# A change to a kernel

A Trainium2 kernel in raw Bass. Each change is traced through the code before it is run; then its result is given, and at the end why.

## The inputs

From the reference program:

~~~python
D_MODEL = 2048
BATCH = 1
SEQ = 256
DEPTH = 2
CHUNK = 64
N_META = 16
ROPE_THETA = 500000.0
NORM_EPS = 1e-5
N_A_LAYERS = DEPTH // 2
N_B_LAYERS = DEPTH - N_A_LAYERS
A_HEADS = 8
A_HEAD_DIM = D_MODEL // (2 * A_HEADS)
A_ROT = A_HEAD_DIM // 4
A_QBLOCK = 128
B_HEAD_DIM = 64
B_Q_HEADS = D_MODEL // B_HEAD_DIM
B_KV_HEADS = 4
B_GROUP = B_Q_HEADS // B_KV_HEADS
B_ROT = B_HEAD_DIM // 4
WINDOW = 128
WINDOW_CHUNKS = WINDOW // CHUNK
DEPTH_2 = 1
Q_BLOCK = 128
SB_HEAD_DIM = 128
SB_WIDTH = D_MODEL // 4
SB_HEADS = SB_WIDTH // SB_HEAD_DIM
FOX_HEAD_DIM = 128
FOX_WIDTH = D_MODEL // 4
FOX_HEADS = FOX_WIDTH // FOX_HEAD_DIM
RWKV_HEAD_DIM = 64
RWKV_WIDTH = D_MODEL // 2
RWKV_HEADS = RWKV_WIDTH // RWKV_HEAD_DIM
DECAY_LORA = 64
AAA_LORA = 64
GATE_LORA = 160
RWKV_IN = 3 * RWKV_WIDTH + DECAY_LORA + AAA_LORA + GATE_LORA
N_BRANCHES = 3
N_IN = 3 * SB_WIDTH + 3 * FOX_WIDTH + FOX_HEADS + RWKV_IN + N_BRANCHES * D_MODEL
D_FF = 4 * D_MODEL
RMS_EPS = 1e-6
def setup_inputs(seed=0):
    out = dict(first_inputs(seed))
    for name, value in second_inputs(seed + 1).items():
        if name != "x":
            out[name + "_2"] = value
    return out
def setup_inputs(seed=0):
    import zlib
    import numpy as np
    out = dict(_drawn_inputs(seed))
    spreads = {}
    factors = {'a_lambda_k2': 3.162,
     'a_subln': 4.431,
     'kv_norm': 8.0,
     'b_norm': 8.0,
     'b_sinks': 8.0,
     'rwkv_k_k_2': 51.884,
     'rwkv_ln_w_2': 2.737,
     'rwkv_ln_b_2': 25.241}
    for name, (base, spread) in spreads.items():
        noise = np.random.default_rng([zlib.crc32(name.encode()), seed]).standard_normal(out[name].shape)
        drawn = base * np.exp(spread * noise) if base else spread * noise
        out[name] = jnp.asarray(drawn.astype(out[name].dtype))
    for name, factor in factors.items():
        out[name] = (out[name] * factor).astype(out[name].dtype)
    return out
~~~

## The kernel

This version passes the check below. Parts that the changes do not touch are left out, as marked.

~~~python
from contextlib import ExitStack
import concourse.bass as bass
import numpy as np
from concourse import mybir
ALU = mybir.AluOpType
ACT = mybir.ActivationFunctionType
F32 = mybir.dt.float32
F32R = mybir.dt.float32r
AX = mybir.AxisListType
D = 2048
SEQ = 256
META = 16
NT = SEQ + META
KT = D // 128
CHUNK = 64
# ... lines 16 to 20 left out
RW_TILES = 8
# ... lines 22 to 27 left out
DECAY = float(np.exp(-0.5))
# ... lines 29 to 36 left out
    at, n = {}, 0
    for name, size in sizes:
        at[name] = (n, n + size)
        n += size
    return at, n
P_AT, P_N = columns([(g, KT) for g in ("a", "kv", "b", "fin", "mix_pre", "mix_post", "mlp_pre", "mlp_post")]
                    + [("lam", 4), ("subln", 2), ("sinks", 32), ("mu_wa", 1), ("mu_g", 2), ("bf", 1),
                       ("rw", 10 * RW_TILES)])
# ... lines 45 to 51 stand in the diff
class Steps:
    def __init__(self, sem, names):
        self.sem, self.per = sem, len(names)
# ... lines 55 to 57 left out
    def step(self, name):
        self.now += 1
        if self.at_[name] != self.now:
            raise ValueError(f"step {name} out of order, at {self.now}")
        self.now %= self.per
        return 1
    def at(self, name, i=0):
        return self.at_[name] + self.per * i
# ... lines 66 to 77 left out
def build(nc, w, x, params, consts, lora, rows, out, spill):
    with ExitStack() as ctx:
# ... lines 80 to 85 left out
        C = sb("C", [128, C_N])
# ... lines 87 to 89 left out
        og = sb("og", [128, KT, NT])
# ... lines 91 to 103 left out
        ps = ctx.enter_context(nc.psum_tensor("ps", [128, 8, 512], F32))
        def c(name, rows=128):
            a, b = C_AT[name]
            return C[0:rows, a:b]
# ... lines 108 to 127 left out
        def phase(name, **steps):
            return {e: Steps(sem(f"{name}_{e}"), s.split()) for e, s in steps.items()}
# ... lines 130 to 164 left out
        def token_tile(pe, q, ahead, k, accs, rh, rl, late=(), between=None):
            slot = q % 2
            high, low = (x[:, slot, :, :].rearrange("p (k c) n -> p k (c n)", k=4) for x in (wh, wl))
# ... lines 168 to 219 left out
        def opening_by_quarter(pe, phase_name, accs, rh, rl, n, split):
# ... lines 221 to 227 left out
            def low(t, kts):
# ... lines 229 to 249 left out
            low(0, range(12, KT)).then_inc(tile_done, 1)
            high(1, range(12, KT))
            low(1, range(12, KT)).then_inc(tile_done, 1)
# ... lines 253 to 269 left out
        def mm(o, lhsT, rhs, start=True, stop=True):
            return nc.tensor.matmul(o, lhsT, rhs, start=start, stop=stop)
# ... lines 272 to 334 left out
        class Factor:
# ... lines 336 to 348 left out
            def dve_col(self, eng):
# ... lines 350 to 352 left out
                nc.vector.tensor_scalar(self.col[:, 0:2], sums[:, 0:2], 1.0 / D, eps[:, self.eps_col:self.eps_col + 1],
                                        ALU.mult, ALU.add)\
                    .then_inc(V.sem, V.step("var"))
# ... lines 356 to 361 left out
                    .then_inc(V.sem, V.step("col"))
# ... lines 363 to 367 left out
                eng.wait_ge(self.V.sem, self.V.at("col"))
# ... lines 369 to 430 left out
                    .then_inc(V.sem, V.step("col"))
# ... lines 432 to 436 left out
                eng.wait_ge(self.V.sem, self.V.at("col"))
# ... lines 438 to 492 left out
        class Product:
# ... lines 494 to 507 left out
            def low(self, eng, t, quarters):
# ... lines 509 to 518 left out
            def ends_two(self, eng):
# ... lines 520 to 523 left out
                for t in range(2):
                    self.high(eng, t, range(3, 4))
                    self.low(eng, t, range(3, 4)).then_inc(tile_done, 1)
# ... lines 527 to 557 left out
            def blocks(self):
                return self.V, [self.V.at(f"t{t % 8}", t // 8) for t in range(16)]
# ... lines 560 to 603 left out
        A_COL, A_NS, A_QS = 30, 33, 48
# ... lines 605 to 649 left out
        def start_dve(dve):
# ... lines 651 to 678 left out
            for name, ready, o, i_ in (("a0", (A.sem, A.at("q1")), q[:, 0], q[:, 1]),
                                       ("a1", (A.sem, A.at("q3")), q[:, 2], q[:, 3]),
                                       ("a2", (V.sem, V.at("a1")), q[:, 0], q[:, 2]),
# ... lines 682 to 696 left out
            dve.wait_ge(factor_a.V.sem, factor_a.V.at("col"))
# ... lines 698 to 777 left out
        def attn_a_scores(pe, i, lower, upper):
# ... lines 779 to 794 left out
            if i:
                pe.wait_ge(V.sem, V.at("var", i - 1))
# ... lines 797 to 801 left out
                ins = nc.tensor.transpose(ps[0:META, 3, 128 * d:128 * d + 128], fa["vT"][:, d, 256:NT], c("ident"))
            ins\
                .then_inc(T.sem, T.step("vt"))
        def attn_a_act(act):
            A, T, V = SA["a"], SA["t"], SA["v"]
            for i in range(HEADS_A):
# ... lines 808 to 839 left out
                def e(n, rows, o, s):
                    nc.scalar.activation(o, s, ACT.Exp, bias=st[0:rows, A_NB + n:A_NB + n + 1],
                                         scale=st[0:rows, A_QS + n // 2:A_QS + n // 2 + 1],
# ... lines 843 to 851 left out
                nc.scalar.activation(fa["ga"][:, 0, :], ps[:, 0, 0:NT], ACT.Silu)\
                    .then_inc(A.sem, A.step("g0"))
# ... lines 854 to 872 left out
                act.wait_ge(V.sem, V.at("var", i))
# ... lines 874 to 877 left out
        def attn_a_dve(dve):
# ... lines 879 to 916 left out
            nc.vector.memset(ps[0:64, 4:6, 80:BLOCK1], NEG).then_inc(SN.sem, SN.step("low"))
            nc.vector.memset(ps[0:64, 4:6, BLOCK1 + 208:META_Q], NEG).then_inc(SN.sem, SN.step("high"))
            for i in range(HEADS_A):
# ... lines 920 to 976 left out
                nc.vector.tensor_scalar(fa["rstd"], ps[:, 2, 0:NT], 1.0 / 256, eps[:, 0:1], ALU.mult, ALU.add)\
                    .then_inc(V.sem, V.step("var"))
# ... lines 979 to 992 left out
                for d in range(2):
                    dve.wait_ge(V.sem, V.at(f"o{d}", i))
                    nc.vector.scalar_tensor_tensor(
                        out=og[:, 2 * i + d, :], in0=fa["o"][:, d, :], scalar=1.0 - LAMBDA_INIT,
                        in1=fa["ga"][:, d, :], op0=ALU.mult, op1=ALU.mult)\
                        .then_inc(V.sem, V.step(f"og{d}"))
# ... lines 999 to 1033 left out
        def kd_copy(eng_copy, steps, h, e):
            to = f2["kd"][64 * h:64 * h + 64].rearrange("p (a b) n -> p a b n", b=2)[:, :, e, :]
            of = f2["kv"][64 * e:64 * e + 64, 0:2, :]
            eng_copy(to[:, :, META:NT], of[:, :, 0:SEQ]).then_inc(steps.sem, steps.step(f"k{h}{e}"))
            eng_copy(to[:, :, 0:META], of[:, :, SEQ:NT]).then_inc(steps.sem, steps.step(f"m{h}{e}"))
# ... lines 1039 to 1112 left out
        def attn_b_pe(pe):
# ... lines 1114 to 1116 left out
            def quad(o, lhsT, rhs, start=True, stop=True):
                return nc.tensor.matmul(o, lhsT, rhs, start=start, stop=stop, skip_group_check=True)
# ... lines 1119 to 1217 left out
        def attn_b_dve(dve):
# ... lines 1219 to 1240 left out
            flat = ps[:, 4:7, :].rearrange("p a b -> p (a b)")
# ... lines 1242 to 1247 left out
            for s in range(STEPS_B):
# ... lines 1249 to 1282 left out
                nc.vector.tensor_tensor(f2["gb"][:, s % 2, :], ps[:, 1, 0:256], f2["rs"][:, 0:256], ALU.mult)\
# ... lines 1284 to 1288 left out
                nc.vector.tensor_tensor(og[:, s, 0:256], ps[:, 4 + s % 2, 0:256], f2["gb"][:, s % 2, :], ALU.mult)\
# ... lines 1290 to 1292 left out
        two = TwoNorms("two", ("fin", "mix_pre"), SEQ, b_out.blocks(),
                       carve([("pairs", 2 * PAIR), ("sq", 2, 2 * SEQ), ("sum", 2 * SEQ), ("gain", KT), ("col", 4), ("rs", SEQ)]))
        NCH = SEQ // CHUNK
# ... lines 1296 to 1302 stand in the diff
                    ("enc", 2, 256), ("t1", 2, 256), ("g", 2, 256), ("bon", 2, 256), ("S", 128), ("R", 128), ("U", 128),
                    ("M", 8, 64), ("lw", 2, 384), ("om", RW_TILES, 3)])
        fz = carve([("pair_y", KT * SEQ), ("z", 24, 256), ("vv", 8, 256), ("p", 4, 384), ("q", 4, 384), ("u", 4, 384),
                    ("fs", 4, 256), ("pad", 384), ("lw", 2, 384), ("om", RW_TILES, 3)])
# ... lines 1307 to 1309 left out
        tmp = {n: og[:, 2 * k:2 * k + 2, 0:256] for k, n in enumerate("r k v kk".split())}
        tmp.update({n: fr[n] for n in "a ec enc t1 g bon".split()})
        zs = C[:, C_AT["cos_a"][0]:C_AT["cos_a"][0] + 1024].rearrange("p (a b) -> p a b", a=4)
        H4 = range(4)
        ST = phase("attn_z",
                   a="va abs exp ln relu zm0 zm1 zm2 ew ya fabs fexp fln frelu " + " ".join(f"x{k}" for k in range(8)) + " vb yb",
                   t="z logw ya f wt yb",
                   v="sq_a l m0 m1 fb ya fl ncum fm0 fm1 fm2 sq_b mx0 mx1 nb rr " + " ".join(f"n{k}" for k in range(8)) + " wt yb")
        z, u = fz["z"], fz["u"]
        zq_a, zk_a, zv_a, zq_b, zk_b, zv_b = (z[:, 4 * k:4 * k + 4, :] for k in range(6))
        fsm = zs[0:SB_HEADS, 3, :]
# ... lines 1321 to 1424 left out
        def zz_act(act):
# ... lines 1426 to 1450 left out
            act.dma_start(fr["lw"], lora[:, 0:2, :]).then_inc(lora_in, 16)
# ... lines 1452 to 1496 left out
            nc.scalar.activation(f[0:4, 2, :], f[0:4, 2, :], ACT.Exp, scale=-1.0)\
# ... lines 1498 to 1501 left out
            nc.scalar.activation(f[0:4, 3, :], f[0:4, 0, :], ACT.Relu, scale=-1.0)\
                .then_inc(A.sem, A.step("frelu"))
            land(range(19, 20))
            S = SS["a"]
            act.wait_ge(SS["v"].sem, SS["v"].at("m0"))
            nc.scalar.activation(zs[0:64, 0, :], zs[0:64, 0, :], ACT.Tanh)\
                .then_inc(S.sem, S.step("tanh"))
# ... lines 1509 to 1514 stand in the diff
            act.wait_ge(V.sem, V.at("nb"))
            for h in H4:
                for k, s_ in enumerate((slice(0, 128), slice(128, 384))):
                    q = 4 * k + h
                    nc.scalar.activation(fz["p"][:, h, s_], ps[:, h, s_], ACT.Exp,
# ... lines 1520 to 1530 left out
        def zz_dve(dve):
            A, T, V, Q = ST["a"], ST["t"], ST["v"], SS["v"]
            flat = "p a b -> p (a b)"
            L, f = fz["p"], fz["fs"]
            old = og[:, 0, 0:256]
# ... lines 1536 to 1610 left out
            def landed(t):
                p_, q = (t - 27) // 3, (t - 27) % 3
                o = tmp["rkv"[q]][:, p_, 1:256]
# ... lines 1614 to 1624 left out
        lv = LEVELS[1:]
        ROUNDS = RW_TILES // 2
        NB = 2 * NCH
        SH = phase("rw_head", v="kk0 kk1", a="sqk nrm", t="kk")
        SLR = phase("low_rank", t="lora")["t"]
        SW = phase("rwkv",
# ... lines 1631 to 1642 stand in the diff
        SKN = phase("key_norm", v="max rec kkn")["v"]
        SMA = phase("merge_a", v="prod sum")["v"]
        SMB = phase("merge_b", v="prod sum")["v"]
        SY = phase("split_yc", a="h0 h1", v="l0 l1")
        Xv = {"M": (fr["M"], fr["cx"])}
        LAND = {5: ("r", 0), 6: ("k", 0), 7: ("v", 0), 8: ("r", 1), 9: ("k", 1), 10: ("v", 1)}
# ... lines 1649 to 1654 stand in the diff
            return (slice(0, 64), slice(64, 128))
        def bank(t):
            return 6 + t % 2 if t < 4 else 6 + (t - 5) % 2
# ... lines 1658 to 1729 left out
        def gate_out(act, i, t):
# ... lines 1731 to 1742 left out
            else:
# ... lines 1744 to 1749 left out
                nc.scalar.activation(tmp[z_][:, p_, :], acc, ACT.Copy,
                                     scale=om[:, 2 * i + 2 + p_, "rkv".index(z_):"rkv".index(z_) + 1])\
# ... lines 1752 to 1762 left out
        def land(dve, i, t):
# ... lines 1764 to 1766 left out
            o = tmp[z_][:, p_, 1:256]
# ... lines 1768 to 1779 left out
            nc.vector.tensor_tensor(xT[:, 4 * i + at:4 * i + at + 2, 0:256], t4[:, :, 0, :], t4[:, :, 1, :], ALU.add)\
                .then_inc(steps.sem, steps.step("sum"))
        def rwkv_pe(pe):
# ... lines 1783 to 1789 stand in the diff
                     for b in range(NCH) for p_ in range(2) for r in range(2)]
            def norm_kk(i):
                pe.wait_ge(HA.sem, HA.at("sqk", i))
                mm(ps[:, 3, :], c("hones"), fr["CA"].rearrange("p a b -> p (a b)"))\
                    .then_inc(HT.sem, HT.step("kk"))
# ... lines 1795 to 1807 stand in the diff
            low_rank(0)
            for i in range(ROUNDS):
                if i == 0:
# ... lines 1811 to 1816 left out
                for b, p_, k, r_, h_ in cells:
                    quad(ps[h_, p_, 128 * b:128 * b + 128], bx[r_, k, :], aq[r_, k, :])
                for b, p_, k, r_, h_ in cells:
                    quad(ps[h_, 2 + p_, 128 * b:128 * b + 128], cx[r_, k, :], aq[r_, k, :])
                pe.wait_ge(V.sem, V.at("rkk", i))
                for b, p_, k, r_, h_ in cells:
                    ins = quad(ps[h_, 4 + p_, 64 * b:64 * b + 64], aq[r_, k, 0:64], bx[r_, k, :])
                ins\
                    .then_inc(T.sem, T.step("grams"))
                for p_ in range(2):
                    ins = mm(ps[:, 4 + p_, 256:512], c("hones"), tmp["enc"][:, p_, :])
                ins\
                    .then_inc(T.sem, T.step("bon"))
                fill(pe, i, range(36, 42))
                pe.wait_ge(V.sem, V.at("ya1", i))
                for at, src in ((0, bx), (256, cx)):
# ... lines 1833 to 1839 stand in the diff
                ins\
                    .then_inc(T.sem, T.step("tr"))
                fill(pe, i, range(42, 48))
                for step, l in enumerate(lv):
                    pe.wait_ge(V.sem, V.at(f"M{l}", i))
                    if step:
                        pe.wait_ge(V.sem, V.at(f"X{lv[step - 1]}", i))
                    M = Xv["M"][step % 2]
                    for b, p_, k, r_, h_ in cells:
                        ins = quad(ps[r_, 4 + p_, 64 * b:64 * b + 64], M[h_, k, :], X[h_, k, :])
# ... lines 1850 to 1852 left out
                    pe.wait_ge(A.sem, A.at(f"t1_{l}", i))
                    pe.wait_ge(V.sem, V.at(f"Y{lv[step - 1]}" if step else "yb1", i))
                    for b in range(NCH):
                        own = cells[4 * b:4 * b + 4]
                        for b, p_, k, r_, h_ in own:
                            if l != lv[-1]:
                                quad(ps[h_, 4 + p_, 256 + 64 * b:320 + 64 * b], Y[r_, k, :], T1[r_, k, :])
# ... lines 1860 to 1864 left out
                pe.wait_ge(V.sem, V.at(f"Y{lv[-1]}", i))
                pe.wait_ge(A.sem, A.at("vT", i))
# ... lines 1867 to 1878 left out
                for n in range(NCH):
                    two, y_ = chunk[n], slice(64 * n, 64 * n + 64)
                    if n:
# ... lines 1882 to 1884 left out
                        ins\
                            .then_inc(T.sem, T.step(f"R{n}"))
                        for at, p_, k, r_, h_ in two:
                            quad(ps[r_, p_, y_], S[r_, at:at + 64], aq[r_, k, 64:128], start=False, stop=False)
                    fill(pe, i, range(68 + 4 * n, 70 + 4 * n))
                    pe.wait_ge(V.sem, V.at(f"R{n}", i))
                    for at, p_, k, r_, h_ in two:
                        ins = quad(ps[h_, 4 + p_, 64:128], Y[r_, k, :], fr["R"][r_, at:at + 64])
                    ins\
                        .then_inc(T.sem, T.step(f"U{n}"))
                    if n < NCH - 1:
                        for at, p_, k, r_, h_ in two:
                            quad(ps[r_, 2 + p_, 0:64], fr["cT"][h_, k, :], fr["vT"][h_, k, :], stop=False)
                    pe.wait_ge(A.sem, A.at(f"U{n}", i))
                    if n < NCH - 1:
                        for at, p_, k, r_, h_ in two:
                            quad(ps[r_, 2 + p_, 0:64], fr["bT"][h_, k, :], fr["U"][h_, at:at + 64], start=False)
                        ahead_r(n + 1)
                        ahead_y(n + 1)
                    for at, p_, k, r_, h_ in two:
                        ins = quad(ps[r_, p_, y_], fr["U"][h_, at:at + 64], fr["BQ"][h_, k, :], start=False)
# ... lines 1906 to 1916 stand in the diff
                pe.wait_ge(A.sem, A.at("sqy", i))
                mm(ps[:, 4, :], c("hones"), tmp["t1"].rearrange("p a b -> p (a b)"))\
                    .then_inc(T.sem, T.step("var"))
                fill(pe, i, range(88, 96))
        def rwkv_act(act):
            A, T, V, HA, HT, HV = SW["a"], SW["t"], SW["v"], SH["a"], SH["t"], SH["v"]
            flat = "p a b -> p (a b)"
            def decays(i):
                act.wait_ge(V.sem, V.at("cb", i))
                nc.scalar.activation(ps[:, 0, :], tmp["t1"].rearrange(flat), ACT.Exp, scale=-DECAY)\
# ... lines 1927 to 1934 stand in the diff
                nc.scalar.activation(ends, ends, ACT.Exp, scale=-DECAY)\
                    .then_inc(A.sem, A.step("end"))
            def head(i):
                act.wait_ge(HV.sem, HV.at("kk1", i))
                nc.scalar.activation(fr["CA"].rearrange("p (a n) t -> p a (n t)", a=2), tmp["kk"], ACT.Square)\
                    .then_inc(HA.sem, HA.step("sqk"))
                act.wait_ge(HT.sem, HT.at("kk", i))
                nc.scalar.activation(ps[:, 3, :], ps[:, 3, :], ACT.Sqrt)\
                    .then_inc(HA.sem, HA.step("nrm"))
            for i in range(ROUNDS):
                if i:
                    gate_out(act, i - 1, 14)
                act.wait_ge(SLR.sem, SLR.at("lora", i))
                for p_ in range(2):
                    w_ = ps[:, 0, 256 * p_:256 * p_ + 256]
# ... lines 1950 to 1956 stand in the diff
                    act.dma_start(fr["lw"], lora[:, 2 * i + 2:2 * i + 4, :]).then_inc(lora_in, 16)
                if i:
# ... lines 1959 to 1965 stand in the diff
                    head(0)
                    take(act, i, 1)
                decays(i)
# ... lines 1969 to 1971 left out
                nc.scalar.activation(in_pairs(fr["vT"]), ps[:, 2:4, 0:256], ACT.Copy)\
                    .then_inc(A.sem, A.step("vT"))
                nc.scalar.activation(in_pairs(fr["bT"]), ps[:, 0:2, 0:256], ACT.Copy, scale=-1.0)\
                    .then_inc(A.sem, A.step("bT"))
                nc.scalar.activation(in_pairs(fr["cT"]), ps[:, 0:2, 256:512], ACT.Copy)\
                    .then_inc(A.sem, A.step("cT"))
                take(act, i, 7)
                for k, l in enumerate(lv):
                    act.wait_ge(T.sem, T.at(f"T{l}", i))
                    nc.scalar.activation(tmp["enc"], ps[:, 4:6, 0:256], ACT.Copy)\
                        .then_inc(A.sem, A.step(f"t1_{l}"))
# ... lines 1983 to 1988 left out
                for n in range(NCH):
                    act.wait_ge(T.sem, T.at(f"U{n}", i))
                    nc.scalar.activation(fr["U"].rearrange("p (a b) -> p a b", a=2), ps[:, 4:6, 64:128], ACT.Copy)\
                        .then_inc(A.sem, A.step(f"U{n}"))
# ... lines 1993 to 1995 left out
                        take(act, i, 12)
                    if n == 3:
# ... lines 1998 to 2004 stand in the diff
                nc.scalar.activation(ps[:, 4, :], ps[:, 4, :], ACT.Sqrt, bias=eps[:, 2:3], scale=1.0 / 64)\
                    .then_inc(A.sem, A.step("root"))
            take(act, ROUNDS - 1, 14)
            take(act, ROUNDS - 1, 15)
            nc.scalar.activation(yh[:, 0:6, :], og[:, 8:14, 0:256], ACT.Copy)\
                .then_inc(SY["a"].sem, SY["a"].step("h0"))
            act.wait_ge(V.sem, V.at("gy", ROUNDS - 1))
            nc.scalar.activation(yh[:, 6:8, :], og[:, 14:16, 0:256], ACT.Copy)\
                .then_inc(SY["a"].sem, SY["a"].step("h1"))
        def rwkv_dve(dve):
            A, T, V, HA, HT, HV = SW["a"], SW["t"], SW["v"], SH["a"], SH["t"], SH["v"]
            aq, bx, cx, S = fr["aq"], fr["bx"], fr["cx"], fr["S"]
            flat = "p a b -> p (a b)"
            r, k, v, kk, ec, enc, t1 = (tmp[n] for n in "r k v kk ec enc t1".split())
            g, bon = tmp["g"], tmp["bon"]
            def mask(name):
                return c(name).unsqueeze(1).to_broadcast([128, NB, 64])
            def mask4(name):
                return c(name).unsqueeze(1).unsqueeze(1).to_broadcast([128, 2, NCH, 64])
            def blocks(x):
                return x.rearrange("p a (n t) -> p a n t", t=CHUNK)
            def of(x):
                return x.rearrange("p (a n) t -> p a n t", a=2)
            def pair(b_):
                return ps[:, b_, :].rearrange("p (a b) -> p a b", a=2)
            def head(i):
                for p_ in range(2):
                    nc.vector.tensor_scalar(kk[:, p_, :], k[:, p_, :], col(2 * i + p_, K_K), None, ALU.mult)\
                        .then_inc(HV.sem, HV.step(f"kk{p_}"))
            def key_norm(i):
                dve.wait_ge(HA.sem, HA.at("nrm", i))
                nc.vector.tensor_scalar(ps[:, 3, :], ps[:, 3, :], 1e-12, None, ALU.max)\
                    .then_inc(SKN.sem, SKN.step("max"))
                dve.wait_ge(SKN.sem, SKN.at("max", i))
                nc.vector.reciprocal(ps[:, 3, :], ps[:, 3, :])\
                    .then_inc(SKN.sem, SKN.step("rec"))
                dve.wait_ge(SKN.sem, SKN.at("rec", i))
                nc.vector.tensor_tensor(kk, kk, pair(3), ALU.mult)\
                    .then_inc(SKN.sem, SKN.step("kkn"))
# ... lines 2044 to 2046 left out
            for i in range(ROUNDS):
                dve.wait_ge(A.sem, A.at("w1", i))
                nc.vector.tensor_tensor_scan(ec.rearrange(flat), c("reset"), ps[:, 0, :], 0.0, ALU.mult, ALU.add)\
                    .then_inc(V.sem, V.step("cum"))
                dve.wait_ge(V.sem, V.at("cum", i))
                if i:
                    dve.wait_ge(V.sem, V.at("gy", i - 1))
                nc.vector.tensor_tensor(t1.rearrange(flat), ec.rearrange(flat), ps[:, 0, :], ALU.subtract)\
                    .then_inc(V.sem, V.step("cb"))
                if i:
                    merge(dve, i - 1, SMB, 2, "g15")
                if i == 0:
                    key_norm(0)
# ... lines 2060 to 2066 stand in the diff
                    .then_inc(V.sem, V.step("k2"))
                dve.wait_ge(A.sem, A.at("ea", i))
                dve.wait_ge(SKN.sem, SKN.at("kkn", i))
                nc.vector.tensor_tensor(of(aq[:, :, 0:64]), blocks(kk), blocks(pair(0)), ALU.mult)\
                    .then_inc(V.sem, V.step("a"))
                dve.wait_ge(A.sem, A.at("ec", i))
# ... lines 2073 to 2085 stand in the diff
                    nc.vector.tensor_scalar(ps[:, 5, 256 * p_:256 * p_ + 256], r[:, p_, :], col(2 * i + p_, R_K), None,
                                            ALU.mult)\
                        .then_inc(V.sem, V.step(f"rk{p_}"))
                dve.wait_ge(V.sem, V.at("rk1", i))
                nc.vector.tensor_tensor(enc, pair(5), k, ALU.mult)\
# ... lines 2091 to 2095 left out
                nc.vector.tensor_tensor(fr["LT"], lt[:, :, 0:64], mask("strict"), ALU.mult)\
                    .then_inc(V.sem, V.step("LT"))
                nc.vector.scalar_tensor_tensor(out=fr["BQ"], in0=lt[:, :, 64:128], scalar=-1.0, in1=mask("incl"),
                                               op0=ALU.mult, op1=ALU.mult)\
                    .then_inc(V.sem, V.step("BQ"))
                nc.vector.tensor_tensor(fr["CA"], cc[:, :, 0:64], mask("strict"), ALU.mult)\
                    .then_inc(V.sem, V.step("CA"))
                nc.vector.tensor_tensor(fr["CQ"], cc[:, :, 64:128], mask("incl"), ALU.mult)\
                    .then_inc(V.sem, V.step("CQ"))
                first_y = (lt[:, 0:4, 0:64], ps[:, 2, 256:512].rearrange("p (n t) -> p n t", t=CHUNK))
# ... lines 2106 to 2114 left out
                dve.wait_ge(T.sem, T.at("bon", i))
# ... lines 2116 to 2119 left out
                nc.vector.tensor_tensor(first_x, first_x, mask4("lev1t"), ALU.mult)\
# ... lines 2121 to 2124 left out
                nc.vector.tensor_tensor(fr["M"], fr["LT"], mask(f"lev{lv[0]}"), ALU.mult)\
                    .then_inc(V.sem, V.step(f"M{lv[0]}"))
                dve.wait_ge(T.sem, T.at("tr", i))
                dve.wait_ge(A.sem, A.at("vT", i))
                begin_y(1, "yb")
                nc.vector.tensor_tensor(cx, fr["LT"], mask(f"lev{lv[1]}"), ALU.mult)\
                    .then_inc(V.sem, V.step(f"M{lv[1]}"))
                land(dve, i, 6)
                for step, l in enumerate(lv):
# ... lines 2134 to 2141 left out
                    if step + 2 < len(lv):
                        nc.vector.tensor_tensor(Xv["M"][step % 2], fr["LT"], mask(f"lev{lv[step + 2]}"), ALU.mult)\
                            .then_inc(V.sem, V.step(f"M{lv[step + 2]}"))
                    if step != 1:
                        land(dve, i, {0: 7, 2: 8, 3: 9, 4: 10}[step])
                for n in range(NCH):
                    dve.wait_ge(T.sem, T.at(f"R{n}", i))
                    nc.vector.tensor_copy(fr["R"].rearrange("p (a b) -> p a b", a=2), ps[:, 4:6, 0:64])\
                        .then_inc(V.sem, V.step(f"R{n}"))
                    if n == NCH - 1:
                        break
                    dve.wait_ge(T.sem, T.at(f"y{n}", i))
                    end = ec[:, :, CHUNK * (n + 1) - 1:CHUNK * (n + 1)].to_broadcast([128, 2, 64])
                    S3 = S.rearrange("p (a b) -> p a b", a=2)
                    if n == 0:
                        nc.vector.tensor_tensor(S3, ps[:, 2:4, 0:64], end, ALU.mult)\
                            .then_inc(V.sem, V.step("P0"))
                    else:
                        nc.vector.tensor_tensor(ps[:, 2:4, 0:64], S3, ps[:, 2:4, 0:64], ALU.add)\
                            .then_inc(V.sem, V.step(f"S{n}"))
                        dve.wait_ge(V.sem, V.at(f"S{n}", i))
# ... lines 2163 to 2177 stand in the diff
                nc.vector.reciprocal(ps[:, 4, :], ps[:, 4, :])\
                    .then_inc(V.sem, V.step("grec"))
                dve.wait_ge(V.sem, V.at("grec", i))
                nc.vector.tensor_tensor(pair(5), enc, pair(4), ALU.mult)\
                    .then_inc(V.sem, V.step("gn"))
                dve.wait_ge(V.sem, V.at("gn", i))
                for p_ in range(2):
                    n_ = ps[:, 5, 256 * p_:256 * p_ + 256]
                    nc.vector.tensor_scalar(n_, n_, col(2 * i + p_, LN_W), col(2 * i + p_, LN_B), ALU.mult, ALU.add)\
                        .then_inc(V.sem, V.step(f"gl{p_}"))
                dve.wait_ge(V.sem, V.at("gl1", i))
                nc.vector.tensor_tensor(pair(5), pair(5), bon, ALU.add)\
                    .then_inc(V.sem, V.step("gb"))
                dve.wait_ge(V.sem, V.at("gb", i))
                nc.vector.tensor_tensor(og[:, 8 + 2 * i:10 + 2 * i, 0:256], pair(5), g, ALU.mult)\
                    .then_inc(V.sem, V.step("gy"))
            dve.wait_ge(SY["a"].sem, SY["a"].at("h0"))
            nc.vector.tensor_tensor(yl[:, 0:6, :], og[:, 8:14, 0:256], yh[:, 0:6, :].bitcast(F32), ALU.subtract)\
                .then_inc(SY["v"].sem, SY["v"].step("l0"))
            dve.wait_ge(SY["a"].sem, SY["a"].at("h1"))
            nc.vector.tensor_tensor(yl[:, 6:8, :], og[:, 14:16, 0:256], yh[:, 6:8, :].bitcast(F32), ALU.subtract)\
                .then_inc(SY["v"].sem, SY["v"].step("l1"))
            merge(dve, ROUNDS - 1, SMB, 2, "g15")
        class Pairs(Split):
            size = 2
            def __init__(self, name, src, pair, n):
                self.src, self.pair, self.n = src, pair, n
                s = phase(name, a=" ".join(f"h{k}" for k in range(8)), v=" ".join(f"l{k}" for k in range(8)))
                self.A, self.V = s["a"], s["v"]
        split_m = Pairs("split_m", xT, (hh, hl), SEQ)
        SGC = phase("gate_c", a=" ".join(f"g{t}" for t in range(10)))["a"]
        SM = phase("bc", v=" ".join(f"m{t} s{t}" for t in range(8)))["v"]
        def bc_pe(pe):
# ... lines 2211 to 2216 left out
            for t in range(8):
# ... lines 2218 to 2223 left out
                else:
                    pe.wait_ge(SW["v"].sem, SW["v"].at("gy", ROUNDS - 1))
# ... lines 2226 to 2328 left out
            pe.wait_ge(V.sem, V.at("col"))
            spread_column(pe, fx["col"], T)
            spin(1, c("ident"), 8)
        def mlp_opening(pe):
# ... lines 2333 to 2346 left out
            def low(k):
# ... lines 2348 to 2361 left out
            def third_rest(half):
                pe.wait_ge(lo_done, 2 * (first_ + 2) + half + 1)
# ... lines 2364 to 2386 left out
        def mix_act(act):
# ... lines 2388 to 2398 left out
                    act.wait_ge(V.sem, V.at("both"))
# ... lines 2400 to 2406 left out
            act.wait_ge(V.sem, V.at("var"))
# ... lines 2408 to 2423 left out
        def mix_dve(dve):
            A, T, V = SX["a"], SX["t"], SX["v"]
            a, b = (P_AT[g][0] for g in ("mix_post", "mlp_pre"))
            nc.vector.tensor_tensor(fx["both"], P[:, a:a + KT], P[:, b:b + KT], ALU.mult)\
                .then_inc(V.sem, V.step("both"))
# ... lines 2429 to 2439 left out
            nc.vector.tensor_scalar(fx["col"], sums, 1.0 / D, eps[:, 1:2], ALU.mult, ALU.add)\
                .then_inc(V.sem, V.step("var"))
            dve.wait_ge(A.sem, A.at("root"))
            nc.vector.reciprocal(fx["col"], fx["col"])\
                .then_inc(V.sem, V.step("col"))
# ... lines 2445 to 2503 left out
        def mlp_act(act):
# ... lines 2505 to 2548 left out
            act.wait_ge(SO["v"].sem, SO["v"].at("var"))
            nc.scalar.activation(fx["col"], fx["col"], ACT.Sqrt)\
                .then_inc(SO["a"].sem, SO["a"].step("root"))
        def mlp_dve(dve):
# ... lines 2553 to 2582 left out
            def mean():
                dve.wait_ge(SN2["t"].sem, SN2["t"].at("sum"))
                nc.vector.tensor_scalar(fx["mean"], sums, 1.0 / D, eps[:, 1:2], ALU.mult, ALU.add)\
                    .then_inc(N.sem, N.step("mean"))
                dve.wait_ge(N.sem, N.at("mean"))
# ... lines 2588 to 2636 left out
            nc.vector.tensor_reduce(fx["col"], parts, AX.X, ALU.add)\
# ... lines 2638 to 2640 left out
            nc.vector.scalar_tensor_tensor(out=fx["col"], in0=fx["col"], scalar=1.0 / D, in1=fx["square"],
                                           op0=ALU.mult, op1=ALU.add)\
                .then_inc(W.sem, W.step("var"))
            dve.wait_ge(O.sem, O.at("root"))
            nc.vector.reciprocal(fx["col"], fx["col"])\
                .then_inc(W.sem, W.step("col"))
            dve.wait_ge(W.sem, W.at("col"))
# ... lines 2648 to 2651 left out
                    ins = nc.vector.scalar_tensor_tensor(out=xt[:, b, n], in0=yg[:, b, n], scalar=fx["col"][:, b:b + 1],
                                                         in1=xt[:, b, n], op0=ALU.mult, op1=ALU.add)
# ... lines 2654 to 2699 left out
        def _(dve):
# ... lines 2701 to 2704 left out
            nc.vector.memset(og[:, 0, 0:128], 1.0).then_inc(eps_set, 1)
# ... lines 2706 to 2762 left out
def constants():
    q = np.arange(128)
    same = (q[:, None] // 64) == (q[None, :] // 64)
    col, row = q[None, :], q[:, None]
    t = {
        "ident": np.eye(128), "ones": np.ones((128, 128)), "hones": same, "tri": row >= col,
        "after": col > row, "not_after": np.where(col <= row, NEG, 0), "future": np.where(col > row, NEG, 0),
# ... lines 2770 to 2775 stand in the diff
    t["reset"] = np.broadcast_to(np.arange(512) % 64 != 0, (128, 512))
    pos = np.concatenate([np.arange(SEQ) + META, np.arange(META)]).astype(np.float32)
    for name, dim in (("a", 32), ("b", 16)):
# ... lines 2779 to 2781 left out
        for r in range(0, 128, 64 if name == "b" else 128):
            half = dim // 2
            cos[r:r + half] = cos[r + half:r + dim] = np.cos(ang)
            sin[r:r + half], sin[r + half:r + dim] = -np.sin(ang), np.sin(ang)
        front = META if name == "a" else 0
        t[f"cos_{name}"], t[f"sin_{name}"] = (np.concatenate([m[:, NT - front:NT], m], axis=1) for m in (cos, sin))
    t["low"] = np.broadcast_to(q < 64, (128, 128))
# ... lines 2789 to 2795 left out
def lay_out(w):
# ... lines 2797 to 2863 left out
        put(np.concatenate([wc[:, 128 * k:128 * k + 128] for k in (2 * j, 2 * j + 1)]))
    lora = np.zeros((128, 3072), np.float32)
# ... lines 2866 to 2872 stand in the diff
        f = slice(2048 * b_, 2048 * b_ + 2048)
        put(w["w_mlp_up_2"][0][:, f])
# ... lines 2875 to 2901 left out
    lora = np.ascontiguousarray(lora.reshape(128, 3, RW_TILES, 128).transpose(0, 2, 1, 3)).reshape(128, RW_TILES, 384)
    return tiles.reshape(128, 2 * N_TILES, TILE // 2), lora, p
def kernel(**inputs):
# ... lines 2905 to 2907 left out
    tiles, lora, p = lay_out(w)
# ... lines 2909 to 2918 left out
~~~

## The check

Each version is built for the chip and then run in the instruction-level simulator with its race detector on. The run must end, and the outputs must be finite and agree with the reference within bounds. A version can fail by a data race, a semaphore race, a deadlock, NaN or inf, wrong values, a read of memory that it has not written, or a refusal by the build. The simulator fills memory that was never written with NaN and refuses most reads of bytes that still belong to an earlier tile. The race detector takes semaphore waits and drains, with what follows from them, as order. Queue order serves between TensorE's matmuls and transposes, except in the row-tile case below; on another engine it does not order a compute instruction's write after an earlier compute instruction's read, whatever the distance. It also counts as data races, when nothing orders them, two engines on one PSUM bank and 32-partition quadrant, reads included; two matmuls from different row tiles of one tiling mode into one bank and quadrant; and two Pool instructions in which different Q7 cores both read or both write the same 16 partitions, the cores being counted from each operand's start partition. A wait on an engine's compute instruction covers its earlier compute instructions. Most reads of SBUF or PSUM bytes last written under another tensor's name are refused, padding included.

## Change 1, to the kernel above

~~~diff
--- before.py
+++ after.py
@@ -45,7 +45,7 @@
 MU_R, MU_K, MU_V, W0, A0, K_K, K_A, R_K, LN_W, LN_B = range(10)
 LEVELS = (1, 2, 4, 8, 16, 32)
 C_AT, C_N = columns([("ident", 128), ("ones", 128), ("hones", 128), ("tri", 128), ("after", 128),
-                     ("not_after", 128), ("future", 128), ("id64", 64), ("strict", 64), ("incl", 64), ("lev1t", 64)]
+                     ("not_after", 128), ("future", 128), ("id64", 64), ("cent", 64), ("strict", 64), ("incl", 64), ("lev1t", 64)]
                     + [(f"lev{b}", 64) for b in LEVELS]
                     + [("reset", 512), ("cos_a", META + NT), ("sin_a", META + NT), ("cos_b", NT), ("sin_b", NT),
                        ("low", 128), ("high", 128), ("neg", 64), ("sel", 4 * 128)])
@@ -1296,7 +1296,7 @@
         VALUES = (8, 9, 10, 11, 23, 24, 25, 26)
         SZ = phase("zz", a=" ".join(f"z{t}" for t in range(3, 33) if t not in VALUES))["a"]
         SLZ = phase("land_z", v="om l0 l1 l2 l3 l4 l5")["v"]
-        SS = phase("rw_small", a="tanh sig0 sig1", v=" ".join(f"d{k} n{k} m{k}" for k in range(3)))
+        SS = phase("rw_small", a="tanh sig0 sig2 sig1", v=" ".join(f"d{k} n{k} m{k}" for k in range(3)))
         fr = carve([("pair_y", KT * SEQ), ("gc", 6, 256), ("aq", 8, 128), ("bx", 8, 64), ("cx", 8, 64), ("LT", 8, 64),
                     ("BQ", 8, 64), ("CA", 8, 64), ("CQ", 8, 64), ("X", 8, 64), ("Y", 8, 64), ("bT", 8, 64),
                     ("cT", 8, 64), ("vT", 8, 64), ("gab", 4, 256), ("tab", 4, 256), ("a", 2, 256), ("ec", 2, 256),
@@ -1509,6 +1509,9 @@
             act.wait_ge(SS["v"].sem, SS["v"].at("m2"))
             nc.scalar.activation(zs[:, 1, :], zs[:, 1, :], ACT.Sigmoid)\
                 .then_inc(S.sem, S.step("sig0"))
+            nc.scalar.activation(zs[96:128, 2, :], zs[32:64, 2, :], ACT.Sigmoid)\
+                .then_inc(S.sem, S.step("sig2"))
+            act.wait_ge(S.sem, S.at("sig2"))
             nc.scalar.activation(zs[32:64, 2, :], zs[32:64, 2, :], ACT.Sigmoid)\
                 .then_inc(S.sem, S.step("sig1"))
             land(range(20, 25))
@@ -1631,12 +1634,12 @@
                    a="w0 w1 a0 a1 g ea ec enc end vT bT cT " + " ".join(f"t1_{b}" for b in lv)
                      + " " + " ".join(f"U{n}" for n in range(NCH)) + " sqy root",
                    t="grams bon tr " + " ".join(f"T{b} dY{b}" for b in lv)
-                     + " " + " ".join(f"R{n} U{n} y{n}" for n in range(NCH)) + " mean var",
+                     + " " + " ".join(f"R{n} U{n} y{n}" for n in range(NCH)) + " var",
                    v="cum cb am0 am1 k2 a q ka b c rk0 rk1 rkk LT BQ CA CQ ya0 ya1 bonus x0 x1 M2 yb0 yb1 "
                      "M4 X2 Y2 M8 X4 Y4 M16 X8 Y8 M32 X16 Y16 Y32 "
                      + " ".join(f"R{n} S{n} P{n}" if 0 < n < NCH - 1 else (f"R{n} P{n}" if n == 0 else f"R{n}")
                                 for n in range(NCH))
-                     + " ys yc grec gn gl0 gl1 gb gy")
+                     + " ys grec gn gl0 gl1 gb gy")
         SF = phase("fill", a="f0 f1 f2 f3 f4 g4 f5 f6 f7 f8 f9 f10 f11 f12 f13 f14 f15 g15")["a"]
         SL = phase("land", v="l5 l6 l7 l8 l9 l10")["v"]
         SHB = phase("first_half", t="b4 b15")["t"]
@@ -1649,6 +1652,8 @@
         def col(pair, k):
             at = P_AT["rw"][0] + 10 * pair + k
             return P[:, at:at + 1]
+        low = ps[:, 0:3, :].rearrange("p a (b n) -> p (a b) n", b=2)
+        low_a, low_g = low[:, 2:6:2, :], low[:, 3:6:2, :]
         def in_pairs(x):
             return x.rearrange("p (a n) t -> p a (n t)", a=2)
         def halves():
@@ -1783,7 +1788,7 @@
             A, T, V, HA, HT, HV = SW["a"], SW["t"], SW["v"], SH["a"], SH["t"], SH["v"]
             aq, bx, cx, S, lw = fr["aq"], fr["bx"], fr["cx"], fr["S"], fr["lw"]
             X, Y, T1 = fr["X"], fr["Y"], tmp["enc"].rearrange("p a (n t) -> p (a n) t", t=CHUNK)
-            id64 = c("id64")
+            id64, cent = c("id64"), c("cent")
             def quad(o, lhsT, rhs, start=True, stop=True):
                 return nc.tensor.matmul(o, lhsT, rhs, start=start, stop=stop, skip_group_check=True)
             cells = [(b, p_, NCH * p_ + b, halves()[r], halves()[r ^ p_])
@@ -1795,13 +1800,13 @@
             def low_rank(i):
                 pe.wait_ge(lora_in, 16 * i + 16)
                 for p_ in range(2):
-                    f = slice(256 * p_, 256 * p_ + 256)
-                    mm(ps[:, 0, f], lw[0:64, p_, 0:128], zs[0:64, 0, :])
-                    mm(ps[:, 1, f], lw[64:128, p_, 0:128], zs[64:128, 0, :])
+                    mm(low[:, p_, :], lw[0:64, p_, 0:128], zs[0:64, 0, :])
+                    mm(low_a[:, p_, :], lw[64:128, p_, 0:128], zs[64:128, 0, :])
                 for p_ in range(2):
-                    f = slice(256 * p_, 256 * p_ + 256)
-                    mm(ps[:, 2, f], lw[:, p_, 128:256], zs[:, 1, :], stop=False)
-                    ins = mm(ps[:, 2, f], lw[32:64, p_, 256:384], zs[32:64, 2, :], start=False)
+                    mm(low_g[:, p_, :], lw[:, p_, 128:256], zs[:, 1, :], stop=False)
+                for p_ in range(2):
+                    r_ = slice(32 + 64 * p_, 64 + 64 * p_)
+                    ins = mm(low_g[:, p_, :], lw[r_, p_, 256:384], zs[r_, 2, :], start=False)
                 ins\
                     .then_inc(SLR.sem, SLR.step("lora"))
             pe.wait_ge(SS["a"].sem, SS["a"].at("sig1"))
@@ -1833,7 +1838,7 @@
                     for b, p_, k, r_, h_ in cells:
                         quad(ps[h_, p_, at + 64 * b:at + 64 * b + 64], src[r_, k, :], id64[r_, :])
                 for b, p_, k, r_, h_ in cells:
-                    quad(ps[h_, 2 + p_, 64 * b:64 * b + 64], tmp["v"][r_, p_, CHUNK * b:CHUNK * b + CHUNK], id64[r_, :])
+                    quad(ps[h_, 2 + p_, 64 * b:64 * b + 64], tmp["v"][r_, p_, CHUNK * b:CHUNK * b + CHUNK], cent[r_, :])
                 for b, p_, k, r_, h_ in cells:
                     if p_:
                         ins = quad(ps[r_, 2, 256 + 64 * b:320 + 64 * b], bx[r_, k, :], aq[r_, k, 0:64])
@@ -1906,11 +1911,9 @@
                     ins\
                         .then_inc(T.sem, T.step(f"y{n}"))
                     fill(pe, i, range(70 + 4 * n, 72 + 4 * n))
-                pe.wait_ge(V.sem, V.at("ys", i))
-                mm(ps[:, 5, :], c("hones"), tmp["t1"].rearrange("p a b -> p (a b)"))\
-                    .then_inc(T.sem, T.step("mean"))
                 fill(pe, i, range(84, 86))
                 if i < ROUNDS - 1:
+                    pe.wait_ge(V.sem, V.at("ys", i))
                     norm_kk(i + 1)
                     low_rank(i + 1)
                 fill(pe, i, range(86, 88))
@@ -1927,8 +1930,8 @@
                     .then_inc(A.sem, A.step("ea"))
                 nc.scalar.activation(ps[:, 5, :], tmp["ec"].rearrange(flat), ACT.Exp, scale=-DECAY)\
                     .then_inc(A.sem, A.step("ec"))
-                act.wait_ge(A.sem, A.at("g", i))
-                nc.scalar.activation(ps[:, 2, :], tmp["ec"].rearrange(flat), ACT.Exp, scale=DECAY)\
+                act.wait_ge(SKN.sem, SKN.at("kkn", i))
+                nc.scalar.activation(ps[:, 3, :], tmp["ec"].rearrange(flat), ACT.Exp, scale=DECAY)\
                     .then_inc(A.sem, A.step("enc"))
                 ends = tmp["ec"][:, :, CHUNK - 1:SEQ:CHUNK]
                 act.wait_ge(A.sem, A.at("enc", i))
@@ -1950,7 +1953,7 @@
                     nc.scalar.activation(w_, w_, ACT.Sigmoid, bias=col(2 * i + p_, W0))\
                         .then_inc(A.sem, A.step(f"w{p_}"))
                 for p_ in range(2):
-                    a_ = ps[:, 1, 256 * p_:256 * p_ + 256]
+                    a_ = low_a[:, p_, :]
                     nc.scalar.activation(a_, a_, ACT.Sigmoid, bias=col(2 * i + p_, A0))\
                         .then_inc(A.sem, A.step(f"a{p_}"))
                 if i < ROUNDS - 1:
@@ -1959,7 +1962,7 @@
                     round_weights(act, "rounds", 16 * i)
                     take(act, i - 1, 15)
                     act.wait_ge(V.sem, V.at("gy", i - 1))
-                nc.scalar.activation(tmp["g"].rearrange(flat), ps[:, 2, :], ACT.Copy)\
+                nc.scalar.activation(tmp["g"], low_g, ACT.Copy)\
                     .then_inc(A.sem, A.step("g"))
                 if i == 0:
                     take(act, i, 0)
@@ -1998,7 +2001,7 @@
                         take(act, i, 13)
                 if i < ROUNDS - 1:
                     head(i + 1)
-                act.wait_ge(V.sem, V.at("yc", i))
+                act.wait_ge(V.sem, V.at("ys", i))
                 nc.scalar.activation(tmp["t1"], tmp["enc"], ACT.Square)\
                     .then_inc(A.sem, A.step("sqy"))
                 act.wait_ge(T.sem, T.at("var", i))
@@ -2060,7 +2063,7 @@
                 dve.wait_ge(A.sem, A.at("a1", i))
                 for p_ in range(2):
                     f = slice(256 * p_, 256 * p_ + 256)
-                    nc.vector.tensor_scalar(ps[:, 4, f], ps[:, 1, f], -1.0, col(2 * i + p_, K_A), ALU.add, ALU.mult)\
+                    nc.vector.tensor_scalar(ps[:, 4, f], low_a[:, p_, :], -1.0, col(2 * i + p_, K_A), ALU.add, ALU.mult)\
                         .then_inc(V.sem, V.step(f"am{p_}"))
                 dve.wait_ge(V.sem, V.at("am1", i))
                 nc.vector.scalar_tensor_tensor(out=k, in0=pair(4), scalar=1.0, in1=k, op0=ALU.add, op1=ALU.mult)\
@@ -2073,13 +2076,13 @@
                 nc.vector.tensor_tensor(of(aq[:, :, 64:128]), blocks(r), blocks(pair(5)), ALU.mult)\
                     .then_inc(V.sem, V.step("q"))
                 dve.wait_ge(V.sem, V.at("a", i))
-                nc.vector.tensor_tensor(kk, kk, pair(1), ALU.mult)\
+                nc.vector.tensor_tensor(kk, kk, low_a, ALU.mult)\
                     .then_inc(V.sem, V.step("ka"))
                 dve.wait_ge(A.sem, A.at("enc", i))
                 dve.wait_ge(V.sem, V.at("ka", i))
-                nc.vector.tensor_tensor(of(bx), blocks(kk), blocks(pair(2)), ALU.mult)\
+                nc.vector.tensor_tensor(of(bx), blocks(kk), blocks(pair(3)), ALU.mult)\
                     .then_inc(V.sem, V.step("b"))
-                nc.vector.tensor_tensor(of(cx), blocks(k), blocks(pair(2)), ALU.mult)\
+                nc.vector.tensor_tensor(of(cx), blocks(k), blocks(pair(3)), ALU.mult)\
                     .then_inc(V.sem, V.step("c"))
                 dve.wait_ge(V.sem, V.at("q", i))
                 for p_ in range(2):
@@ -2163,15 +2166,11 @@
                         nc.vector.tensor_tensor(S3, ps[:, 2:4, 0:64], end, ALU.mult)\
                             .then_inc(V.sem, V.step(f"P{n}"))
                 dve.wait_ge(T.sem, T.at(f"y{NCH - 1}", i))
-                nc.vector.tensor_copy(t1, ps[:, 0:2, 0:256])\
+                nc.vector.tensor_copy(enc, ps[:, 0:2, 0:256])\
                     .then_inc(V.sem, V.step("ys"))
                 if i < ROUNDS - 1:
                     dve.wait_ge(SL.sem, SL.at("l10", i))
                     head(i + 1)
-                dve.wait_ge(T.sem, T.at("mean", i))
-                nc.vector.scalar_tensor_tensor(out=enc, in0=pair(5), scalar=-1.0 / 64, in1=t1,
-                                               op0=ALU.mult, op1=ALU.add)\
-                    .then_inc(V.sem, V.step("yc"))
                 if i < ROUNDS - 1:
                     key_norm(i + 1)
                 dve.wait_ge(A.sem, A.at("root", i))
@@ -2770,6 +2769,7 @@
     }
     own, half = row % 64, col[:, 0:64]
     t["id64"], t["strict"], t["incl"] = own == half, own < half, own <= half
+    t["cent"] = (own == half) - 1.0 / 64
     for b in LEVELS:
         t[f"lev{b}"] = (own // (2 * b) == half // (2 * b)) & ((own // b) % 2 == 0) & ((half // b) % 2 == 1)
     t["lev1t"] = (own // 2 == half // 2) & (own % 2 == 1) & (half % 2 == 0)
@@ -2866,7 +2866,7 @@
     lora[0:64, 0:1024] = w["rwkv_w_up_2"][0]
     lora[64:128, 0:1024] = w["rwkv_a_up_2"][0]
     lora[:, 1024:2048] = w["rwkv_g_up_2"][0][0:128]
-    lora[32:64, 2048:3072] = w["rwkv_g_up_2"][0][128:160]
+    lora[32:64, 2048:3072] = lora[96:128, 2048:3072] = w["rwkv_g_up_2"][0][128:160]
     for g in range(8):
         put(w["w_out_2"][0][:, 256 * g:256 * g + 256])
     for b_ in range(4):
~~~

### Trace

1. Hunks in order.
- Constants: `("cent", 64)` goes into `C_AT` after `id64`. Later columns shift by 64, and C grows by 256 bytes per partition if it is fp32.
- `SS["a"]` gains step `sig2`, between `sig0` and `sig1`.
- `zz_act`: a Sigmoid from zs[32:64, 2] to zs[96:128, 2], then a wait, then the in-place `sig1`.
- `SW`: T loses `mean`, V loses `yc`.
- `low`, `low_a`, `low_g` are views of PSUM banks 0 to 2.
- `rwkv_pe`: `cent` replaces `id64` for the v transpose; `low_rank` writes the new views; the `mean` matmul goes; a wait on `ys` stands before `norm_kk`.
- `rwkv_act`: `enc` moves from bank 2 to bank 3 and waits on `kkn`; the a sigmoids, the g copy and the wait before `sqy` change.
- `rwkv_dve`: `am`, `ka`, `b`, `c` read other banks; `ys` writes `enc`; `yc` goes.
- Host: `t["cent"]`, and a second copy of the last 32 gate rows in lora rows 96 to 127.

2. `cent`: `(own == half) - 1.0 / 64` has shape (128, 64), and 63/64 and -1/64 are exact. The transpose `quad(ps[h_, 2 + p_, ...], tmp["v"][r_, ...], cent[r_, :])` contracts over 64 channels of one head, so it gives v[j, t] minus the head mean. Is y then centred? The printed state and y matmuls use `vT`, `U` and S with the value index free, and `end` scales S by key rows only, so everything is linear in v per value channel. The skipped first y terms (1867 to 1878) are not visible. The mean over the head is then zero up to rounding, so dropping `yc` is algebraically right. The bonus is added after the norm; its v factor is in skipped lines, and `tmp["v"]` itself stays uncentred.

3. `sig2`: zs[32:64, 2] is read first, `act.wait_ge(S.sem, S.at("sig2"))` follows, then `sig1` overwrites it. This closes the write after read on ACT. The step order matches `"tanh sig0 sig2 sig1"`, and PE waits on `sig1`, which covers `sig2`. Rows 96 to 127 there held rope constants; their readers are in skipped lines, and the ACT wait on `m2` is what orders them.

4. The views: `ps[:, 0:3, :]` as six blocks of 256. Blocks 0 and 1 are bank 0. `low_a` takes blocks 2 and 4: bank 1 columns 0 to 255 and bank 2 columns 0 to 255. `low_g` takes blocks 3 and 5: bank 1 columns 256 to 511 and bank 2 columns 256 to 511. So a and g now share banks 1 and 2; before, a had bank 1 and g bank 2.

5. `low_rank` on PE. Row tile 0 (K=64) writes bank 0; row tile 64 writes banks 1 and 2. Two K=64 row tiles never share a bank. The K=128 g matmuls write banks 1 and 2. Then K=32 at rows 32 to 63 writes bank 1 and K=32 at rows 96 to 127 writes bank 2: different banks again. Accumulation: the Trainium skill's PSUM page says that a starting matmul clears the bits of its whole bank. In bank 1 the order is a0 start, g0 start, g0 accumulate; in bank 2 a1 start, g1 start, g1 accumulate. No start falls inside an open group. The weights `lw[96:128, p_, 256:384]` come from the host line `lora[32:64, ...] = lora[96:128, ...]`, and the DMA loads all partitions.

6. Do ACT and VectorE meet in banks 1 and 2? ACT in round i: `w0 w1`, `a0 a1`, the lw DMA, then `if i:` round_weights, `take(act, i - 1, 15)`, `act.wait_ge(V.sem, V.at("gy", i - 1))`, then `nc.scalar.activation(tmp["g"], low_g, ACT.Copy)`, which reads banks 1 and 2 on all partitions. VectorE: `dve.wait_ge(A.sem, A.at("a1", i))`, then `tensor_scalar(ps[:, 4, f], low_a[:, p_, :], ...)`, which reads bank 1 for p_=0 and bank 2 for p_=1. Step `a1` precedes `g` in A, so that wait does not cover the copy.

7. Round 0: VectorE runs `key_norm(0)` before `am0`; it waits on `HA.at("nrm", 0)`. ACT issues `nrm` in `head(0)` after the g copy, so that wait covers `g`. Round 0 is ordered.

8. Round 1: `key_norm(1)` ran in round 0's tail, and its `nrm` precedes ACT's round 1. Before `am0`, VectorE waits on `w1`, `cum`, `gy` of round 0, whatever `merge(dve, 0, SMB, 2, "g15")` waits on, and `a1`. The gate `g15` of round 0 comes from `take(act, 0, 15)`, which stands before the g copy on ACT, so it does not cover it; merge's body is partly skipped, but its arguments name only that gate. The other direction: ACT's copy waits on `gy` of round 0, which precedes `am0` of round 1. Neither engine waits for the other. The first wait that would cover `g` is on `ea`, after `am0`, `am1` and `k2`. Rounds 2 and 3 repeat this. ACT reads bank 1 columns 256 to 511 while VectorE may read bank 1 columns 0 to 255, on the same quadrants, and bank 2 likewise. The PSUM page counts two engines reading one bank and quadrant as a collision, disjoint columns included, and the check counts reads too.

9. `enc` into bank 3: ACT waits on `kkn`, VectorE's last use of bank 3. For i=0 that needs `nrm` from `head(0)`, issued earlier on ACT, so there is no cycle. VectorE's `b` and `c` wait on `enc`; PE's next writes to banks 2 and 3 follow `rkk`. `ka` reads `low_a` after `ea`, which covers `g`.

10. Tail: VectorE writes `enc` after `y3`, and PE's reads of T1 lie before that. ACT's Square into t1 waits on `ys`; VectorE had waited on `ea`, so ACT's old read of t1 is covered. PE waits on `ys` before `norm_kk` and `low_rank` reuse banks 0 to 3. ACT's head needs `kk1`, given after `ys`; PE's `kk` needs `sqk`; `var` needs `sqy`. The chain moves forward without a cycle. Bank 4 for `var` is free: `sqy` covers U3 and `ys` covers R3. `gn` writes bank 5 after `root`.

11. Weighing: the arithmetic, steps and deadlock order hold where printed. One fault stands, the unordered ACT `g` copy and VectorE `am0`/`am1` on banks 1 and 2 from round 1. No printed wait orders the pair, so the forecast is a reported PSUM bank conflict.

Verdict before the run: it fails with a data race (chance of passing: 6 in 100).

### Result

The version failed with a data race.

~~~text
PsumBankConflict: PSUM bank conflict (core 0): DVE READ(ps) and the earlier Activation READ(ps) both use PSUM bank 1, partitions 0-31, and nothing orders them: the earlier instruction is Activation instruction #765 and engine DVE is only synchronized with Activation instructions through #763.
Prior Instruction I-1701 : ACT Activation wait:S[rwkv_v]>=54 out=[dt.float32@arena_set+16384:[[19114, 128], [1, 512]]] in=[dt.float32@ps_set+768:[[4096, 128], [512, 2], [1, 256]], 0, 1, 0] func=ActivationFunctionType.Copy  update:S[rwkv_a]++1
Current Instruction I-4720 : DVE TensorScalarPtr wait:S[rwkv_a]>=27 out=[dt.float32@ps_set+2048:[[4096, 128], [1, 256]]] in=[dt.float32@ps_set+512:[[4096, 128], [1, 256]], -1, dt.float32@P_set+196:[[250, 128], [1, 1]]] op0=AluOpType.add reverse0=False op1=AluOpType.mult reverse1=False apply_transpose=False is_tensor_scalar_addr=False is_scalar_tensor_tensor=False is_tensor_tensor_scan=False negate_second_output=False  update:S[rwkv_v]++1
~~~

## Trying a fix

Step 8 found it. VectorE's `am0` waits for `rwkv_a>=27`, which is `a1` of round 1 at 23 steps a round; Activation #765, the `low_g` copy, gives 28. The repair must make VectorE wait on `g`, which also covers `a1` and both banks.

~~~diff
--- before.py
+++ after.py
@@ -2061,5 +2061,5 @@
                 if i == 0:
                     key_norm(0)
-                dve.wait_ge(A.sem, A.at("a1", i))
+                dve.wait_ge(A.sem, A.at("g", i))
                 for p_ in range(2):
                     f = slice(256 * p_, 256 * p_ + 256)
~~~

The wait on `g` orders the copy before both `low_a` reads in every round, and step counts stay the same. In the printed lines the copy needs only `gy` of the round before and ACT work that `merge` already awaits through `g15`; round 0 is covered by `nrm`. A cycle is therefore unlikely. The remaining risk is a second conflict hidden behind the first, in the moved `enc`, the shared banks or left-out readers of the reused rows. Chance of passing: 88 in 100.

The patched version passed the check.

The run confirms that the wait on `g` orders the pair and that no second fault shows in the check; the patched version was not run on a chip. The patch cures the fault and gives up the freedom to run `am0`, `am1` and `k2` before the copy.

"The repair must make VectorE wait on `g`" is too strong: separate banks, or, from round 1 on, an ACT wait on `am1` before the copy, would also part the two. In round 0 that ACT wait would deadlock: `am1` stands behind `key_norm(0)`, which waits for `nrm`, and ACT issues `nrm` only after the copy. That `merge` awaits `g15` is likely, resting on left-out lines.

## Why change 1 failed

The rule is in the check and the message: two engines on one bank and quadrant, reads included, need an order between them. The kernel before the change was protected by placement: a alone in bank 1, g alone in bank 2.

The PSUM page reports that a ScalarE read overlapping a VectorE read of one bank and quadrant raises an error, at disjoint columns too, and mostly returns wrong data. On a chip the kernel's result would be at risk whenever the two reads overlap; this was not run on one.

The trace in hindsight. Step 8 decided it, and step 7's account of why round 0 is ordered also stands.

Step 9 is false in "PE's next writes to banks 2 and 3 follow `rkk`": the quads into `ps[h_, 2 + p_, ...]` from `cx` are issued before `pe.wait_ge(V.sem, V.at("rkk", i))`. What holds them back is in left-out lines.

Step 3's claim that `m2` orders the old readers of rows 96 to 127 rests on left-out lines; step 2's linearity rests partly on them. The patched version keeps `cent`, `sig2` and the removal of `yc`, which settles those doubts for the check.

To carry over. When a change repacks PSUM so that two quantities share a bank, list every engine's access to either of them, reads included, and find the wait that orders each cross-engine pair with a 32-partition quadrant in common, also in the rounds after the first, where an incidental wait may be gone.
